# A change to a kernel

A Trainium2 kernel in Tile for eight cores. Each change is traced through the code before it is run; then its result is given, and at the end why.

## The inputs

From the reference program:

~~~python
D_MODEL = 1024
BATCH = 1
SEQ = 2048
DEPTH = 1
GRID_W = 64
CTX_LEN = 256
N_HEADS = 16
N_KV_HEADS = 4
HEAD_DIM = D_MODEL // N_HEADS
Q_GROUP = N_HEADS // N_KV_HEADS
WINDOW = 128
BLOCK = 128
ROPE_THETA = 10000.0
N_POOL_GROUPS = 4
POOL_WINDOWS = (2, 4, 8, 16)
POOL_WIDTH = D_MODEL // 2
POOL_GROUP_DIM = POOL_WIDTH // N_POOL_GROUPS
Q_WIDTH = N_HEADS * HEAD_DIM
KV_WIDTH = N_KV_HEADS * HEAD_DIM
N_BRANCHES = 2
GATE_WIDTH = N_BRANCHES * D_MODEL
IN_WIDTH = Q_WIDTH + 2 * KV_WIDTH + POOL_WIDTH + GATE_WIDTH
D_FF = 4 * D_MODEL
N_MOD = 6
ALPHA = (2.0 * DEPTH) ** 0.25
BETA = (8.0 * DEPTH) ** -0.25
LN_EPS = 1e-6
NEG_INF = -1e30
kernel_name = "hybrid_pool_swa_dit_block"
_first_inputs = setup_float32
_narrow_inputs = setup_float32
~~~

The reference program's inputs, by name, type and shape, before any split over the cores:

~~~text
x: bfloat16 [1, 2048, 1024]
c: bfloat16 [1, 1024]
ctx: bfloat16 [1, 256, 1024]
c_ctx: bfloat16 [1024]
w_ada: bfloat16 [1, 1024, 6144]
b_ada: bfloat16 [1, 6144]
w_in: bfloat16 [1, 1024, 4096]
w_attn_branch: bfloat16 [1, 1024, 1024]
w_pool: bfloat16 [1, 4, 128, 256]
pool_scale: bfloat16 [1, 1024]
attn_sink: bfloat16 [1, 16]
w_out: bfloat16 [1, 1024, 1024]
ln1_g: bfloat16 [1, 1024]
ln1_b: bfloat16 [1, 1024]
w_mlp_in: bfloat16 [1, 1024, 4096]
w_mlp_out: bfloat16 [1, 4096, 1024]
ln2_g: bfloat16 [1, 1024]
ln2_b: bfloat16 [1, 1024]
~~~

## The kernel

This version passes the check below.

~~~python
import math
import ml_dtypes
import numpy as np
import concourse.bass as bass
from concourse import mybir
from concourse.libnrt import PhysicalAddress, get_dma_mask_from_physical, logical_to_physical_core_id
F32 = mybir.dt.float32
BF = mybir.dt.bfloat16
ACT = mybir.ActivationFunctionType
OP = mybir.AluOpType
ET = mybir.EngineType
D = 1024
ALPHA = 2.0 ** 0.25
EPS = 1e-6
NC = 8
ROWS = 256
GROUPS = [list(range(NC))]
def input_shard_spec():
    rows = (None, ("core_a", "core_b", "hbm"), None)
    return {"x": rows, "ctx": rows}
def _tables():
    bf = ml_dtypes.bfloat16
    d = np.arange(128) % 64
    half, dd = d // 32, d % 32
    inv = 1.0 / (10000.0 ** ((dd % 16) / 16.0))
    sign = np.where(dd < 16, -1.0, 1.0)
    cs = np.zeros((NC, 128, 2, ROWS), np.float64)
    for p in range(NC):
        pos = np.arange(ROWS) + p * ROWS
        coord = np.where(half[:, None] == 0, (pos // 64)[None], (pos % 64)[None])
        ang = coord * inv[:, None]
        cs[p, :, 0] = np.cos(ang)
        cs[p, :, 1] = np.sin(ang) * sign[:, None]
    sq = np.zeros((128, 2, 128))
    sq[:, 0] = np.eye(128)
    partner = np.where(dd < 16, np.arange(128) + 16, np.arange(128) - 16)
    sq[partner, 1, np.arange(128)] = 1.0
    j, i = np.arange(128)[:, None], np.arange(128)[None]
    mk = np.zeros((NC, 128, 2, 2, 128))
    mk[:, :, :, 0] = (j >= i)[None, :, None]
    mk[:, :, :, 1] = (j <= i)[None, :, None]
    mk[0, :, 0, 0] = 0.0
    mk[NC - 1, :, 1, 1] = 0.0
    ic = np.zeros((NC, 4, ROWS))
    t = np.arange(2048)
    for g, w in enumerate((2, 4, 8, 16)):
        cnt = np.clip(t + w // 2, 0, 2048) - np.clip(t - w // 2, 0, 2048)
        ic[:, g] = (1.0 / cnt).reshape(NC, ROWS)
    fl = np.ones((NC, 2))
    fl[0, 0] = 0.0
    fl[NC - 1, 1] = 0.0
    one = np.zeros((NC, 2, 128))
    one[4:, 0] = 1.0
    one[4:6, 1] = 1.0
    return dict(
        cs=cs.astype(bf), sq=sq.astype(bf), mk=mk.astype(bf), ic=ic.astype(bf),
        fl=fl.astype(np.float32), one=one.astype(bf),
    )
def kernel(tc, ins, outs):
    nc = tc.nc
    out = outs[0]
    T = {k: nc.inline_tensor(v, name="tbl_" + k) for k, v in _tables().items()}
    x, ctx = ins["x"], ins["ctx"]
    w_ada, w_in = ins["w_ada"][0], ins["w_in"][0]
    w_ab, w_pool, w_out = ins["w_attn_branch"][0], ins["w_pool"][0], ins["w_out"][0]
    w1, w2 = ins["w_mlp_in"][0], ins["w_mlp_out"][0]
    from contextlib import ExitStack
    es = ExitStack()
    with es:
        const = es.enter_context(tc.sbuf_pool(name="const", bufs=1))
        ring = es.enter_context(tc.sbuf_pool(name="ring", bufs=10))
        small = es.enter_context(tc.sbuf_pool(name="small", bufs=4))
        mid = es.enter_context(tc.sbuf_pool(name="mid", bufs=1))
        psum = es.enter_context(tc.psum_pool(name="psum", bufs=4))
        psz = es.enter_context(tc.psum_pool(name="psz", bufs=1))
        def acc(name="acc"):
            return psum.tile([128, 512], F32, name=name, tag="acc")
        pid = nc.sync.partition_id()
        wz = const.tile([128, 256], BF, name="wz")
        nc.vector.memset(wz[:], 0.0)
        x_both = const.tile([128, 2, D], BF, name="x_both")
        x_own = [x_both[:, i, :] for i in range(2)]
        cT = [const.tile([128, 8], BF, name=f"cT{i}") for i in range(2)]
        nc.scalar.dma_start(out=x_both[:], in_=x[0].rearrange("(n p) d -> p n d", p=128))
        nc.scalar.dma_start(out=cT[0][:], in_=ins["c"][0].rearrange("(p j) -> p j", j=8))
        nc.scalar.dma_start(out=cT[1][:], in_=ins["c_ctx"].rearrange("(p j) -> p j", j=8))
        wa_v = w_ada.rearrange("(p j) n -> p j n", j=8)
        wa1 = ring.tile([128, 8, 512], BF, name="wa1", tag="ring")
        nc.sync.dma_start(out=wa1[:, :, 0:256], in_=wa_v[:, :, bass.ds(pid * 256, 256)])
        sq = const.tile([128, 2, 128], BF, name="sq")
        nc.sync.dma_start(out=sq[:], in_=T["sq"][:])
        b_ada = ins["b_ada"]
        bada1 = const.tile([1, 256], BF, name="bada1")
        nc.sync.dma_start(out=bada1[:], in_=b_ada[0:1, bass.ds(pid * 256, 256)])
        one = const.tile([1, 2, 128], BF, name="one")
        nc.sync.dma_start(out=one[:], in_=T["one"][bass.ds(pid, 1)])
        ident = sq[:, 0, :]
        att_cm = tc.sbuf_pool(name="att", bufs=1)
        att = att_cm.__enter__()
        early_cm = tc.sbuf_pool(name="early", bufs=1)
        early = early_cm.__enter__()
        cx = early.tile([32, D], BF, name="cx")
        w_in_v = w_in.rearrange("(k p) n -> p k n", p=128)
        w_k = early.tile([128, 8, 256], BF, name="w_k")
        w_v = [early.tile([128, 4, 256], BF, name=f"w_v{i}") for i in range(2)]
        nc.sync.dma_start(out=w_k[:], in_=w_in_v[:, :, 1024:1280])
        nc.sync.dma_start(out=w_v[0][:], in_=w_in_v[:, 0:4, 1280:1536])
        first = tc.manual_schedule(engines={ET.PE, ET.DVE, ET.Activation})
        first.__enter__()
        ones = const.tile([128, 2], BF, name="ones")
        nc.vector.memset(ones[:], 1.0)
        mhalf = const.tile([128, 1], F32, name="mhalf")
        nc.vector.memset(mhalf[:], -0.5)
        def warm(n):
            for _ in range(n):
                w_ = acc("warm")
                nc.tensor.matmul(w_[:, 0:256], wz[:, 0:128], wz[:], start=True, stop=True)
        th = small.tile([128, 2, 8], F32, name="th", bufs=1)
        nc.scalar.activation(th[:, 0, 0:1], wz[:, 0:1], ACT.Tanh)
        sc = const.tile([128, 8, 2], BF, name="sc")
        thx = small.tile([128, 2, 8], F32, name="thx", bufs=1)
        for i in range(2):
            nc.scalar.activation(th[:, i, :], cT[i][:], ACT.Tanh, scale=0.5)
        m1 = const.tile([128, 2, 2], F32, name="m1")
        g1all = const.tile([128, 8, 4], F32, name="g1all")
        def mod_cols(ps, w, n, ncol, bias, flag):
            for c in range(n):
                o_ = ps[:, c * ncol:c * ncol + ncol]
                cc_ = slice(c * 128, c * 128 + 128)
                nc.tensor.matmul(o_, bias[0:1, cc_], ones[0:1, 0:ncol], start=True, stop=False)
                nc.tensor.matmul(o_, flag, ones[0:1, 0:ncol], start=False, stop=False)
                for j in range(8):
                    nc.tensor.matmul(o_, w[:, j, cc_], sc[:, j, 0:ncol], start=False, stop=(j == 7))
        def mod1_send():
            pm = acc("pm1")
            mod_cols(pm, wa1, 2, 2, bada1, one[0:1, 0, :])
            add = nc.scalar.activation(m1[:].rearrange("p a b -> p (a b)"), pm[:, 0:4], ACT.Copy)
            with tc.collective(replica_groups=GROUPS, shared_outs=[g1all[:]], sems=1) as cc:
                inc = cc.remote_dma_broadcast_einops(g1all[:], m1[:].rearrange("p a b -> p (a b)"), remote_sem=cc.sems[0], repeat="R p f -> S p R f")
                cc.wait_inc(cc.sems[0], inc, acquire=[g1all[:]])
            return add
        def bn(src, n=128):
            st = small.tile([128, 2, 6], F32, name="st")[0:n]
            for h in range(2):
                nc.vector.bn_stats(st[:, h, :], src[:, h * 512:h * 512 + 512])
            return st
        def bn_end(st, n=128):
            mv = small.tile([128, 2], F32, name="mv")[0:n]
            ve = small.tile([128, 1], F32, name="ve")[0:n]
            rs = small.tile([128, 1], F32, name="rs")[0:n]
            nc.vector.bn_aggr(mv, st.rearrange("p a b -> p (a b)"))
            nc.vector.tensor_scalar(ve, mv[:, 1:2], EPS, None, OP.add)
            nc.gpsimd.tensor_tensor(rs, ve, mhalf[0:n], OP.pow)
            return mv, rs
        uO = [early.tile([128, ROWS], BF, name=f"uO{k}") for k in range(8)]
        def normalize(src, st):
            xn = early.tile([128, D], BF, name="xn", bufs=2)
            nc.vector.tensor_scalar(xn[:], src, st[0][:, 0:1], st[1], OP.subtract, OP.mult)
            return xn
        def transposes(xns):
            tps = [psum.tile([128, 4, ROWS], BF, name="tp", tag="acc") for _ in range(2)]
            for i, xn in enumerate(xns):
                for k in range(8):
                    nc.tensor.transpose(tps[k % 2][:, k // 2, i * 128:i * 128 + 128], xn[:, k * 128:k * 128 + 128], ident)
                warm(1 + i)
            return tps
        def modulate(tps, dst):
            for k in range(8):
                cl = slice(k % 2 * 2, k % 2 * 2 + 1)
                s_, b_ = g1all[:, 4 + k // 2, cl], g1all[:, k // 2, cl]
                if k % 2:
                    nc.scalar.activation(dst[k][:], tps[1][:, k // 2, :], ACT.Identity, bias=b_, scale=s_)
                else:
                    nc.vector.tensor_scalar(dst[k][:], tps[0][:, k // 2, :], s_, b_, OP.mult, OP.add)
        warm(27)
        st0 = bn_end(bn(x_own[0]))
        for i in range(2):
            nc.vector.scalar_tensor_tensor(thx[:, i, :], th[:, i, :], 1.0, cT[i][:], OP.add, OP.mult)
        nc.vector.tensor_scalar(sc[:].rearrange("p j c -> p c j"), thx[:], 0.5, None, OP.mult)
        jk = early.tile([128, D], BF, name="jk")
        sm = small.tile([128, 2], F32, name="sm", bufs=1)
        m_2 = small.tile([128, 1], F32, name="m_2", bufs=1)
        mv1 = small.tile([128, 1], F32, name="mv1", bufs=1)
        ve1 = small.tile([128, 1], F32, name="ve1", bufs=1)
        rs1 = small.tile([128, 1], F32, name="rs1", bufs=1)
        nc.scalar.activation(jk[:], x_own[1], ACT.Copy, accum_out=sm[:, 0:1])
        nc.scalar.activation(jk[:], x_own[1], ACT.Square, scale=1.0 / 32.0, accum_out=sm[:, 1:2])
        m1_add = mod1_send()
        nc.vector.tensor_scalar(mv1[:], sm[:, 0:1], 1.0 / D, None, OP.mult)
        nc.vector.tensor_tensor(m_2[:], mv1[:], mv1[:], OP.mult)
        nc.vector.scalar_tensor_tensor(ve1[:], sm[:, 1:2], EPS, m_2[:], OP.add, OP.subtract)
        nc.gpsimd.tensor_tensor(rs1[:], ve1[:], mhalf[:], OP.pow)
        st1 = (mv1[:], rs1[:])
        xn_o = [normalize(x_own[i], st) for i, st in enumerate((st0, st1))]
        def queue_after(inst, prev):
            tc.add_manual_dep(inst.ins, prev.ins.name, mybir.DependencyInfo(mybir.DependencyClass.NoSync, mybir.DependencyReason.DATA), reason="queue order")
            return inst
        first_load, hold = [], [m1_add]
        def load(dst, src):
            d = nc.sync.dma_start(out=dst, in_=src)
            if not first_load:
                tc.add_manual_dep(d.ins, hold[-1].ins.name, mybir.DependencyInfo(mybir.DependencyClass.Sync, mybir.DependencyReason.DATA), reason="after the exchange's source")
                first_load.append(d)
            else:
                queue_after(d, first_load[0])
            return d
        def load_ring(src, name):
            t = ring.tile([128, 8, 512], BF, name=name, tag="ring")
            load(t[:], src)
            return t
        def win(cols):
            return w_in.rearrange("(k p) n -> p k n", p=128)[:, :, cols]
        def load_g(i):
            return load_ring(win(slice(2048 + i * 512, 2560 + i * 512)), f"w_g{i}")
        def regroup(i, raw_q):
            t_ = ring.tile([128, 8, 512], BF, name=f"w_q{i}", tag="ring")
            for k in range(8):
                nc.vector.tensor_copy(t_[:, k, :].rearrange("p (j hh d) -> p hh j d", j=4, hh=2), raw_q[:, k, :].rearrange("p (hh j d) -> p hh j d", hh=2, j=4))
            return t_
        load(w_v[1][:], w_in_v[:, 4:8, 1280:1536])
        load(cx[:], ctx[0])
        w_p = load_ring(win(slice(1536, 2048)), "w_p")
        cs = const.tile([128, 2, ROWS], BF, name="cs")
        load(cs[:], T["cs"][bass.ds(pid, 1)])
        wa2 = load_ring(wa_v[:, :, bass.ds(pid * 512 + 2048, 512)], "wa2")
        bada2 = const.tile([1, 512], BF, name="bada2")
        load(bada2[:], b_ada[0:1, bass.ds(pid * 512 + 2048, 512)])
        w_g = [load_g(0), load_g(1)]
        warm(4)
        tp_o = transposes(xn_o)
        modulate(tp_o, uO)
        slab = [att.tile([128, 552], BF, name=f"slab{i}") for i in range(4)]
        sk = [s_[:, 0:256].rearrange("p (c t) -> p c t", c=2) for s_ in slab]
        sv = [s_[:, 256:520].rearrange("p (h e) -> p h e", h=4) for s_ in slab]
        sp_ = [s_[:, 520:552].rearrange("p (g t) -> p g t", g=4) for s_ in slab]
        vc = att.tile([128, 2, 4, 66], BF, name="vc")
        nc.vector.memset(vc[:, :, :, 64:66], 1.0)
        for i in (1, 2):
            nc.vector.memset(sv[i][:, :, 64:66], 1.0)
        qT = [att.tile([128, 2, 4, 128], BF, name=f"qT{i}") for i in range(2)]
        tg = [mid.tile([128, 4, ROWS], BF, name=f"tg{i}") for i in range(4)]
        NE = 272
        pe = att.tile([128, 4, NE], BF, name="pe")
        kvc = att.tile([128, 4, 32], BF, name="kvc")
        kvall = att.tile([128, 8, 4, 32], BF, name="kvall")
        uC = early.tile([128, 4, 2, 32], BF, name="uC")
        m2 = const.tile([128, 4], F32, name="m2")
        g2all = const.tile([128, 8, 4], F32, name="g2all")
        def proj2(lhs, rhs, name):
            ps = acc(name)
            for c in range(2):
                for k in range(8):
                    nc.tensor.matmul(ps[:, c * 256:c * 256 + 256], lhs(c, k), rhs(k), start=(k == 0), stop=(k == 7))
            return ps
        def v_proj(i):
            ps = acc("pv")
            for k in range(8):
                nc.tensor.matmul(ps[:, 0:256], uO[k][:, i * 128 - 128:i * 128], w_v[k // 4][:, k % 4, :], start=(k == 0), stop=(k == 7))
            nc.scalar.activation(sv[i][:, :, 0:64], ps[:, 0:256].rearrange("p (h d) -> p h d", h=4), ACT.Copy)
        def p_proj(g):
            ps = acc("pp")
            for k in range(8):
                nc.tensor.matmul(ps[:, 0:256], w_p[:, k, g * 128:g * 128 + 128], uO[k][:], start=(k == 0), stop=(k == 7))
            nc.scalar.activation(pe[:, g, 8:264], ps[:, 0:256], ACT.Copy)
        def rope_raw(ps):
            raw = att.tile([128, 512], BF, name="raw", bufs=3)
            nc.scalar.activation(raw[:], ps[:], ACT.Copy)
            return raw
        def rope_perm(raw):
            pp = acc("prm")
            nc.tensor.matmul(pp[:], sq[:, 1, :], raw[:], start=True, stop=True)
            return pp
        def rope_mix(raw, pp, cos, sin, split):
            t2 = att.tile([128, 512], BF, name="t2", bufs=2)
            nc.vector.tensor_tensor(split(raw[:]), split(raw[:]), cos, OP.mult)
            nc.vector.tensor_tensor(split(t2[:]), split(pp[:]), sin, OP.mult)
            return t2
        def gate_pair(i, parts=(0, 1, 2, 3), open_=[]):
            if parts[0] == 0:
                open_.append(acc("pg"))
            ps = open_[-1]
            for part in parts:
                c2, ks = part // 2, range(part % 2 * 4, part % 2 * 4 + 4)
                c = i * 2 + c2
                for k in ks:
                    nc.tensor.matmul(ps[:, c2 * 256:c2 * 256 + 256], w_g[c // 4][:, k, (c % 4) * 128:(c % 4) * 128 + 128], uO[k][:], start=(k == 0), stop=(k == 7))
            if parts[-1] == 3:
                nc.scalar.activation(tg[i // 2][:, i % 2 * 2:i % 2 * 2 + 2, :].rearrange("p c t -> p (c t)"), ps[:], ACT.Tanh, scale=0.5)
        pks = [acc("pk") for _ in range(2)]
        for k in range(8):
            for c in range(2):
                nc.tensor.matmul(pks[c][:, 0:256], w_k[:, k, c * 128:c * 128 + 128], uO[k][:], start=(k == 0), stop=(k == 7))
        raw_ko = att.tile([128, 512], BF, name="raw", bufs=3)
        for c in range(2):
            nc.scalar.activation(raw_ko[:, c * 256:c * 256 + 256], pks[c][:, 0:256], ACT.Copy)
        st_c = bn_end(bn(cx[:], n=32), n=32)
        xn_c = early.tile([32, D], BF, name="xn_c")
        nc.vector.tensor_scalar(xn_c[:], cx[:], st_c[0][:, 0:1], st_c[1], OP.subtract, OP.mult)
        for i in (1, 2):
            v_proj(i)
        tp_c = psum.tile([128, 4, 2, 32], BF, name="tp_c", tag="acc")
        for k in range(8):
            nc.tensor.transpose(tp_c[:, k // 2, k % 2, :], xn_c[:, k * 128:k * 128 + 128], sq[0:32, 0, 0:32])
        pp_ko = rope_perm(raw_ko)
        g1c = g1all[:].rearrange("p r (j c) -> p c r j", c=2)
        tcx = early.tile([128, 4, 2, 32], F32, name="tcx")
        nc.vector.tensor_tensor(tcx[:], tp_c[:], g1c[:, 1, 4:8].unsqueeze(3).to_broadcast([128, 4, 2, 32]), OP.mult)
        nc.vector.tensor_tensor(uC[:], tcx[:], g1c[:, 1, 0:4].unsqueeze(3).to_broadcast([128, 4, 2, 32]), OP.add)
        for g in range(4):
            p_proj(g)
            if g == 1:
                pc_ = acc("pkc")
                for ch in range(4):
                    for k in range(8):
                        nc.tensor.matmul(pc_[:, ch * 32:ch * 32 + 32], (w_k[:, k, :] if ch < 2 else w_v[k // 4][:, k % 4, :])[:, ch % 2 * 128:ch % 2 * 128 + 128], uC[:, k // 2, k % 2, :], start=(k == 0), stop=(k == 7))
                nc.scalar.activation(kvc[:].rearrange("p a b -> p (a b)"), pc_[:, 0:128], ACT.Copy)
        bc = lambda a: a.unsqueeze(1).to_broadcast([128, 2, 256])
        two = lambda v: v.rearrange("p (c t) -> p c t", c=2)
        t2 = rope_mix(raw_ko, pp_ko, bc(cs[:, 0]), bc(cs[:, 1]), two)
        for i in (1, 2):
            ts_ = slice(i * 128 - 128, i * 128)
            nc.vector.tensor_tensor(sk[i], two(raw_ko[:])[:, :, ts_], two(t2[:])[:, :, ts_], OP.add)
        nc.vector.tensor_copy(sp_[1], pe[:, :, 8:16])
        slab_done = nc.vector.tensor_copy(sp_[2], pe[:, :, 256:264])
        del first_load[0]
        hold.append(slab_done)
        w_qr = [load_ring(win(slice(i * 512, i * 512 + 512)), f"w_qr{i}") for i in range(2)]
        mk = const.tile([128, 2, 2, 128], BF, name="mk")
        load(mk[:], T["mk"][bass.ds(pid, 1)])
        sink = const.tile([128, 16], F32, name="sink")
        sinkb = const.tile([128, 16], BF, name="sinkb")
        load(sinkb[:], ins["attn_sink"][0:1, :].to_broadcast([128, 16]))
        pm2 = acc("pm2")
        mod_cols(pm2, wa2, 4, 1, bada2, one[0:1, 1, :])
        nc.vector.tensor_copy(m2[:], pm2[:, 0:4])
        with tc.collective(replica_groups=GROUPS, shared_outs=[kvall[:], g2all[:], slab[0][:], slab[3][:]], sems=3) as cc:
            flat = "p a b -> p (a b)"
            for arm in tc.SwitchCoreId([ET.Pool]):
                r = arm.logical % NC
                phys = [logical_to_physical_core_id(arm.logical - r + i, arm.node_id_4) for i in range(NC)]
                mask = 0xFFFF
                for p in phys:
                    mask &= get_dma_mask_from_physical(p, phys[0])
                inc0 = cc.remote_dma_broadcast_einops(kvall[:].rearrange("p r a b -> p r (a b)"), kvc[:].rearrange(flat), remote_sem=cc.sems[0], repeat="R p f -> S p R f")
                for dst, src, to in ((slab[3], slab[1], (r + NC - 1) % NC), (slab[0], slab[2], (r + 1) % NC)):
                    a_ = PhysicalAddress.from_phys(phys[to])
                    cc.remote_dma(dst[:], src[:], remote_sem=cc.sems[2], pid=a_.pnc, routing_id=arm.pa.rid, dma_engine_mask=mask)
                inc1 = cc.remote_dma_broadcast_einops(g2all[:], m2[:], remote_sem=cc.sems[1], repeat="R p f -> S p R f")
                cc.wait_inc(cc.sems[0], inc0, acquire=[kvall[:]])
                cc.wait_inc(cc.sems[2], 2 * mask.bit_count(), acquire=[slab[0][:], slab[3][:]])
                cc.wait_inc(cc.sems[1], inc1, acquire=[g2all[:]])
        def vc_rows():
            vcp = psum.tile([128, 2, 2, 128], BF, name="vcp", tag="acc")
            for i in range(2):
                for v in range(2):
                    nc.tensor.transpose(vcp[:, i, v, :], kc[:, 2 + v, i * 128:i * 128 + 128], ident)
            nc.vector.tensor_copy(vc[:, :, :, 0:64], vcp[:].rearrange("p i v (b d) -> p i (v b) d", b=2))
        csq = cs[:].unsqueeze(2).to_broadcast([128, 2, 2, 256])
        def q_part(kp, jj, c, open_=[]):
            if c == 0:
                open_.append(acc("pq"))
            ps = open_[-1]
            cq = slice((jj * 2 + c) * 128, (jj * 2 + c) * 128 + 128)
            for k in range(8):
                nc.tensor.matmul(ps[:, c * 256:c * 256 + 256], w_q[kp][:, k, cq], uO[k][:], start=(k == 0), stop=(k == 7))
            if c == 1:
                raws[kp, jj] = rope_raw(ps)
        raws, q_done = {}, []
        def q_fin(kp, jj):
            raw = raws[kp, jj]
            pp = rope_perm(raw)
            jt = lambda v: v.rearrange("p (j t) -> p j t", j=2)
            t2 = rope_mix(raw, pp, csq[:, 0], csq[:, 1], jt)
            s4 = lambda v: v.rearrange("p (j t q) -> p t j q", j=2, t=2)
            q_done.append(nc.vector.tensor_tensor(qT[kp][:, :, jj * 2:jj * 2 + 2, :], s4(raw[:]), s4(t2[:]), OP.add))
        gate_pair(0)
        gate_pair(1)
        kvt = att.tile([128, 4, 8, 32], BF, name="kvt")
        nc.vector.tensor_copy(kvt[:].rearrange("p c r t -> p r c t"), kvall[:])
        kc = kvt[:].rearrange("p c r t -> p c (r t)")
        w_q = [regroup(0, w_qr[0])]
        gate_pair(2)
        vc_rows()
        nc.vector.tensor_scalar(sink[:], sinkb[:], 80.0, None, OP.min)
        nc.scalar.activation(sink[:], sink[:], ACT.Exp)
        w_q.append(regroup(1, w_qr[1]))
        gate_pair(3)
        for jj in range(2):
            for c in range(2):
                q_part(0, jj, c)
        q_part(1, 0, 0)
        q_fin(0, 0)
        q_part(1, 0, 1)
        q_fin(0, 1)
        q_part(1, 1, 0)
        q_part(1, 1, 1)
        first.__exit__(None, None, None)
        second = tc.manual_schedule(engines={ET.PE})
        second.__enter__()
        fl = const.tile([128, 2], F32, name="fl")
        load(fl[:], T["fl"][bass.ds(pid, 1)].to_broadcast([128, 2]))
        ic = const.tile([128, 4, ROWS], BF, name="ic")
        load(ic[:].rearrange("p g t -> p (g t)"), T["ic"][bass.ds(pid, 1)].rearrange("o g t -> o (g t)").to_broadcast([128, 4 * ROWS]))
        w_g.append(load_g(2))
        w_g.append(load_g(3))
        w_pl = const.tile([128, 4, 256], BF, name="w_pl")
        load(w_pl[:], w_pool.rearrange("g c d -> c g d"))
        ps_col = const.tile([128, 8], BF, name="ps_col")
        load(ps_col[:], ins["pool_scale"][0].rearrange("(k p) -> p k", p=128))
        w_abt = [load_ring(w_ab.rearrange("(k p) n -> p k n", p=128)[:, :, i * 512:i * 512 + 512], f"w_ab{i}") for i in range(2)]
        w_ot = [load_ring(w_out.rearrange("(k p) n -> p k n", p=128)[:, :, i * 512:i * 512 + 512], f"w_o{i}") for i in range(2)]
        lnb = {}
        for nm in ("ln1_g", "ln1_b", "ln2_g", "ln2_b"):
            lnb[nm] = const.tile([128, D], BF, name=nm)
            load(lnb[nm][:], ins[nm][0:1, :].to_broadcast([128, D]))
        attnT = [[mid.tile([128, 4, 128], BF, name=f"attnT{t}{h}") for h in range(2)] for t in range(2)]
        ao = [mid.tile([128, 16, 64], BF, name=f"ao{t}") for t in range(2)]
        den = att.tile([128, 2, 16], F32, name="den")
        rec = att.tile([128, 2, 16], F32, name="rec")
        s2 = att.tile([128, 4, NE], BF, name="s2")
        s4 = att.tile([128, 3, NE], BF, name="s4")
        pooled = mid.tile([128, 4, ROWS], BF, name="pooled")
        psf = const.tile([128, 8], F32, name="psf")
        g2bf = const.tile([128, 8, 4], BF, name="g2bf")
        gb = const.tile([128, 2, D], BF, name="gb")
        def pooling():
            queue_after(nc.vector.tensor_scalar(pe[:, :, 0:8], sp_[0], fl[:, 0:1], None, OP.mult), q_done[-1])
            queue_after(nc.vector.tensor_scalar(pe[:, :, 264:272], sp_[3], fl[:, 1:2], None, OP.mult), q_done[-1])
            nc.vector.tensor_tensor(s2[:, :, 0:271], pe[:, :, 0:271], pe[:, :, 1:272], OP.add)
            nc.vector.tensor_tensor(pooled[:, 0, :], s2[:, 0, 7:263], ic[:, 0, :], OP.mult)
            nc.vector.tensor_tensor(s4[:, :, 0:269], s2[:, 1:4, 0:269], s2[:, 1:4, 2:271], OP.add)
            nc.vector.tensor_tensor(pooled[:, 1, :], s4[:, 0, 6:262], ic[:, 1, :], OP.mult)
            nc.vector.tensor_tensor(s2[:, 2:4, 0:265], s4[:, 1:3, 0:265], s4[:, 1:3, 4:269], OP.add)
            nc.vector.tensor_tensor(pooled[:, 2, :], s2[:, 2, 4:260], ic[:, 2, :], OP.mult)
            nc.vector.tensor_tensor(s4[:, 2, 0:257], s2[:, 3, 0:257], s2[:, 3, 8:265], OP.add)
            nc.vector.tensor_tensor(pooled[:, 3, :], s4[:, 2, 0:256], ic[:, 3, :], OP.mult)
            q_done.append(nc.vector.tensor_tensor(pooled[:], pooled[:], pe[:, :, 8:264], OP.subtract))
        def mod2_use(gi):
            if gi == 0:
                queue_after(nc.vector.tensor_copy(g2bf[:], g2all[:]), q_done[-1])
            r0, f = ((0, 0.5 / ALPHA), (6, 1.0 / ALPHA))[gi]
            for h in range(2):
                pb = psz.tile([128, 2, 512], F32, name="pbz", tag="z", bufs=2)[:, 0, :] if gi else acc("pb")[:]
                for c in range(4):
                    nc.tensor.matmul(pb[:, c * 128:c * 128 + 128], g2bf[:, r0 + h, c:c + 1].to_broadcast([128, 128]), ident, start=True, stop=True)
                dst = gb[:, gi, h * 512:h * 512 + 512]
                if gi:
                    nc.scalar.activation(dst, pb, ACT.Copy, scale=f)
                else:
                    q_done.append(queue_after(nc.vector.tensor_scalar(dst, pb, f, None, OP.mult), q_done[-1]))
        def pool_gate(c):
            nc.vector.tensor_scalar(tg[2 + c // 4][:, c % 4, :], tg[2 + c // 4][:, c % 4, :], 1.0, psf[:, c:c + 1], OP.add, OP.mult)
        def pool_out(c2):
            pl = acc("ppl")
            for c1 in range(2):
                c = c2 * 2 + c1
                nc.tensor.matmul(pl[:, c1 * 256:c1 * 256 + 256], w_pl[:, c // 2, (c % 2) * 128:(c % 2) * 128 + 128], pooled[:, c // 2, :], start=True, stop=True)
            d_ = tg[2 + c2 // 2][:, c2 % 2 * 2:c2 % 2 * 2 + 2, :].rearrange("p c t -> p (c t)")
            nc.vector.tensor_tensor(d_, pl[:], d_, OP.mult)
        def psf_cast():
            queue_after(nc.vector.tensor_copy(psf[:], ps_col[:]), q_done[-1])
        def scores(t, kp, kt):
            sps = psz.tile([128, 2, 512], F32, name="sps", tag="z", bufs=2)
            for b in range(2):
                sl = slice(b * 64, b * 64 + 64)
                if kt < 3:
                    kk = sk[t + kt][sl, kp, :]
                else:
                    kk = kc[sl, kp, (kt - 3) * 128:(kt - 3) * 128 + 128]
                nc.tensor.matmul(sps[:, b, :], kk, qT[kp][sl, t].rearrange("p j q -> p (j q)"), start=True, stop=True)
            pt_ = att.tile([128, 2, 512], BF, name="pt_", bufs=8)
            nc.scalar.activation(pt_[:], sps[:], ACT.Exp, scale=0.125)
            if kt in (0, 2):
                mv_ = pt_[:].rearrange("p b (j q) -> p (b j) q", j=4)
                mb = mk[:, t, kt // 2, :].unsqueeze(1).to_broadcast([128, 8, 128])
                eng = nc.vector if t == kp == 1 and kt == 2 else nc.gpsimd
                eng.tensor_tensor(mv_, mv_, mb, OP.mult)
            return pt_
        ao_done = []
        def scale_wo(i, ks, prev=None):
            for k in ks:
                queue_after(nc.vector.tensor_tensor(w_ot[i][:, k, :], w_ot[i][:, k, :], gb[:, 0, i * 512:i * 512 + 512], OP.mult), prev or ao_done[-1])
        def v_of(t, kt, kv, n):
            return sv[t + kt][:, kv, 0:n] if kt < 3 else vc[:, kt - 3, kv, 0:n]
        def weighted(t, kp, b, pts):
            kv = kp * 2 + b
            pa = acc("pa")
            for j in range(4):
                for n, kt in enumerate(KTS):
                    nc.tensor.matmul(pa[:, j * 65:j * 65 + 65], pts[kt][:, b, j * 128:j * 128 + 128], v_of(t, kt, kv, 65), start=(n == 0), stop=(n == 4))
            pav = pa[:, 0:260].rearrange("p (j e) -> p j e", j=4)
            hs = slice(kv * 4, kv * 4 + 4)
            nc.vector.tensor_tensor(den[:, t, hs], pav[:, :, 64], sink[:, hs], OP.add)
            nc.vector.tensor_scalar(ok[:, t, hs], pav[:, :, 64], 1e25, None, OP.is_le)
            nc.vector.scalar_tensor_tensor(okb[:, t, hs], den[:, t, hs], 1e-25, ok[:, t, hs], OP.is_ge, OP.mult)
            nc.vector.reciprocal(rec[:, t, hs], den[:, t, hs])
            ao_done.append(None)
            ao_done[-1] = nc.vector.tensor_tensor(ao[t][:, hs, :], pav[:, :, 0:64], rec[:, t, hs].unsqueeze(2).to_broadcast([128, 4, 64]), OP.mult)
        KTS = (0, 2, 1, 3, 4)
        from functools import partial
        ok = att.tile([128, 2, 16], F32, name="ok")
        okb = att.tile([128, 2, 16], BF, name="okb")
        n_ok = att.tile([1, 1], mybir.dt.int32, name="n_ok")
        def count_ok():
            pc = acc("pc")
            nc.tensor.matmul(pc[0:1, 0:32], ones[:, 0:1], okb[:].rearrange("p t h -> p (t h)"), start=True, stop=True)
            with nc.allow_low_precision(reason="a sum of ones, exact in int32"):
                nc.vector.tensor_reduce(n_ok[:], pc[0:1, 0:32], axis=mybir.AxisListType.X, op=OP.add)
        def q_fins():
            q_fin(1, 0)
            q_fin(1, 1)
            pooling()
        def q_fins():
            q_fin(1, 0)
            q_fin(1, 1)
            pooling()
        gq = [partial(gate_pair, i, (h,)) for i in (4, 5, 6) for h in range(4)]
        pe_fill = [q_fins] + gq[0:6] + [partial(mod2_use, 0)] + gq[6:]
        dve_fill = {(1, 0, 4): (0, range(4)), (1, 1, 0): (0, range(4, 8)), (1, 1, 3): (1, range(4))}
        def next_fill(n=1):
            for _ in range(n):
                if pe_fill:
                    pe_fill.pop(0)()
        prev = None
        for kp in range(2):
            for t in range(2):
                pts = {}
                for n, kt in enumerate(KTS):
                    pts[kt] = scores(t, kp, kt)
                    if n == 1 and prev is not None:
                        weighted(*prev[:2], 0, prev[2])
                    elif n == 2 and prev is not None:
                        weighted(*prev[:2], 1, prev[2])
                    else:
                        next_fill()
                    if (kp, t, n) in dve_fill:
                        scale_wo(*dve_fill[kp, t, n])
                prev = (t, kp, pts)
        weighted(*prev[:2], 0, prev[2])
        weighted(*prev[:2], 1, prev[2])
        next_fill(100)
        gate_pair(7, (0, 1))
        count_ok()
        psf_cast()
        for c in range(6):
            pool_gate(c)
        pool_out(0)
        pool_out(1)
        gate_pair(7, (2, 3))
        early_cm.__exit__(None, None, None)
        n_val = nc.values_load(n_ok[0:1, 0:1], min_val=0, max_val=4096)
        with tc.sbuf_pool(name="again", bufs=1) as again, tc.If(n_val < 4096):
            mbias = again.tile([128, 2, 2, 128], F32, name="mbias")
            for t in range(2):
                for i in range(2):
                    pm_ = psum.tile([128, 128], BF, name="pm_", tag="acc")
                    nc.tensor.transpose(pm_[:], mk[:, t, i, :], ident)
                    nc.vector.tensor_scalar(mbias[:, t, i, :], pm_[:], 1.0, 1e30, OP.subtract, OP.mult)
            sraw = again.tile([128, 16], F32, name="sraw")
            nc.vector.tensor_copy(sraw[:], sinkb[:])
            qs = again.tile([128, 2, 2, 128], BF, name="qs")
            with tc.For_i(0, 4, hint_engines=()) as j:
                for kp in range(2):
                    nc.vector.tensor_copy(qs[:, kp], qT[kp][:, :, bass.ds(j, 1), :].rearrange("p t o q -> p t (o q)"))
                for t, kp, b in [(t, kp, b) for t in range(2) for kp in range(2) for b in range(2)]:
                    kv, sl = kp * 2 + b, slice(b * 64, b * 64 + 64)
                    hd = bass.ds(j + kv * 4, 1)
                    sps = psz.tile([128, 2, 512], F32, name="sag", tag="z", bufs=2)
                    q_ = qs[sl, kp, t, :]
                    for n in range(3):
                        nc.tensor.matmul(sps[:, 0, n * 128:n * 128 + 128], q_, sk[t + n][sl, kp, :], start=True, stop=True)
                    nc.tensor.matmul(sps[:, 1, 0:256], q_, kc[sl, kp, :], start=True, stop=True)
                    sa = again.tile([128, 640], F32, name="sa", bufs=2)
                    nc.scalar.activation(sa[:, 0:384], sps[:, 0, 0:384], ACT.Copy, scale=0.125)
                    nc.scalar.activation(sa[:, 384:640], sps[:, 1, 0:256], ACT.Copy, scale=0.125)
                    for i in range(2):
                        nc.vector.tensor_tensor(sa[:, i * 256:i * 256 + 128], sa[:, i * 256:i * 256 + 128], mbias[:, t, i, :], OP.add)
                    mx = again.tile([128, 4], F32, name="mx", bufs=2)
                    nc.vector.tensor_reduce(mx[:, 0:1], sa[:], axis=mybir.AxisListType.X, op=OP.max)
                    nc.vector.tensor_tensor(mx[:, 0:1], mx[:, 0:1], sraw[:, hd], OP.max)
                    nc.vector.tensor_scalar(mx[:, 1:2], mx[:, 0:1], -1.0, None, OP.mult)
                    pr = again.tile([128, 640], BF, name="pr", bufs=2)
                    dn = again.tile([128, 2], F32, name="dn", bufs=2)
                    nc.scalar.activation(pr[:], sa[:], ACT.Exp, bias=mx[:, 1:2], accum_out=dn[:, 0:1])
                    nc.scalar.activation(dn[:, 1:2], sraw[:, hd], ACT.Exp, bias=mx[:, 1:2])
                    nc.vector.tensor_tensor(dn[:, 0:1], dn[:, 0:1], dn[:, 1:2], OP.add)
                    nc.vector.reciprocal(dn[:, 1:2], dn[:, 0:1])
                    tpp = psum.tile([128, 5, 128], BF, name="tpp", tag="acc")
                    for kt in range(5):
                        nc.tensor.transpose(tpp[:, kt, :], pr[:, kt * 128:kt * 128 + 128], ident)
                    prT = again.tile([128, 5, 128], BF, name="prT", bufs=2)
                    nc.vector.tensor_copy(prT[:], tpp[:])
                    po = acc("po")
                    for kt in range(5):
                        nc.tensor.matmul(po[:, 0:64], prT[:, kt, :], v_of(t, kt, kv, 64), start=(kt == 0), stop=(kt == 4))
                    nc.vector.tensor_scalar(ao[t][:, hd, :].rearrange("p o d -> p (o d)"), po[:, 0:64], dn[:, 1:2], None, OP.mult)
        att_cm.__exit__(None, None, None)
        late = es.enter_context(tc.sbuf_pool(name="late", bufs=1, reuse_waits="tile"))
        mT = [[mid.tile([128, 4, 128], BF, name=f"mT{t}{f}") for f in range(2)] for t in range(2)]
        x1 = [late.tile([128, D], BF, name=f"x1_{t}") for t in range(2)]
        u2T = [[late.tile([128, 128], BF, name=f"u2T{t}{k}") for k in range(8)] for t in range(2)]
        tps = {}
        def attn_t(t):
            tps = [psum.tile([128, 4, 128], BF, name="tpa", tag="acc") for _ in range(2)]
            for k in range(8):
                nc.tensor.transpose(tps[k // 4][:, k % 4, :], ao[t][:, 2 * k:2 * k + 2, :].rearrange("p h d -> p (h d)"), ident)
            nc.scalar.activation(attnT[t][0][:], tps[0][:], ACT.Copy)
            q_done.append(nc.vector.tensor_copy(attnT[t][1][:], tps[1][:]))
        def merge(t, f):
            tcol = slice(t * 128, t * 128 + 128)
            pa = acc("pad")
            for c4 in range(4):
                for k in range(8):
                    nc.tensor.matmul(pa[:, c4 * 128:c4 * 128 + 128], w_abt[f][:, k, c4 * 128:c4 * 128 + 128], attnT[t][k // 4][:, k % 4, :], start=(k == 0), stop=(k == 7))
            ma = mid.tile([128, 4, 128], BF, name="ma", bufs=2)
            nc.vector.scalar_tensor_tensor(ma[:], tg[f][:, :, tcol], 1.0, pa[:].rearrange("p (c t) -> p c t", c=4), OP.add, OP.mult)
            nc.vector.tensor_tensor(mT[t][f][:], ma[:], tg[2 + f][:, :, tcol], OP.add)
        def out_start(t, n, ks, zs):
            if ks[0] == 0:
                nc.tensor.matmul(zs[n], ident, x_own[t][:, n * 512:n * 512 + 512], start=True, stop=False)
            for k in ks:
                nc.tensor.matmul(zs[n], mT[t][k // 4][:, k % 4, :], w_ot[n][:, k, :], start=False, stop=(k == 7))
        def out_norm(t, zs):
            st = small.tile([128, 2, 6], F32, name="st2")
            for h in range(2):
                nc.vector.bn_stats(st[:, h, :], zs[h])
            mv = small.tile([128, 2], F32, name="mv2")
            ve = small.tile([128, 1], F32, name="ve2")
            rs = small.tile([128, 1], F32, name="rs2")
            nc.vector.bn_aggr(mv[:], st[:].rearrange("p a b -> p (a b)"))
            nc.vector.tensor_scalar(ve[:], mv[:, 1:2], EPS / ALPHA ** 2, None, OP.add)
            nc.gpsimd.tensor_tensor(rs[:], ve[:], mhalf[:], OP.pow)
            hc = [slice(h * 512, h * 512 + 512) for h in range(2)]
            onf = [late.tile([128, 512], F32, name=f"onf{h}", bufs=1) for h in range(2)]
            for h in range(2):
                nc.vector.scalar_tensor_tensor(onf[h][:], zs[h], mv[:, 0:1], lnb["ln1_g"][:, hc[h]], OP.subtract, OP.mult)
            st_ = small.tile([128, 2, 6], F32, name="st")
            for h in range(2):
                nc.vector.scalar_tensor_tensor(x1[t][:, hc[h]], onf[h][:], rs[:], lnb["ln1_b"][:, hc[h]], OP.mult, OP.add)
                nc.vector.bn_stats(st_[:, h, :], x1[t][:, hc[h]])
            mv = small.tile([128, 2], F32, name="mv")
            ve = small.tile([128, 1], F32, name="ve")
            rs = small.tile([128, 1], F32, name="rs")
            nc.vector.bn_aggr(mv[:], st_[:].rearrange("p a b -> p (a b)"))
            nc.vector.tensor_scalar(ve[:], mv[:, 1:2], EPS, None, OP.add)
            nc.gpsimd.tensor_tensor(rs[:], ve[:], mhalf[:], OP.pow)
            xn2 = late.tile([128, D], BF, name="xn2", bufs=2)
            q_done.append(nc.vector.tensor_scalar(xn2[:], x1[t][:], mv[:, 0:1], rs[:], OP.subtract, OP.mult))
            return xn2
        def acc_bf(name):
            return psum.tile([128, 8, 128], BF, name=name, tag="acc")
        def to_u2(t, xn2):
            tps = [psum.tile([128, 4, 128], BF, name="tp2", tag="acc") for _ in range(2)]
            for k in range(8):
                nc.tensor.transpose(tps[k % 2][:, k // 2, :], xn2[:, k * 128:k * 128 + 128], ident)
            for k in range(8):
                if k % 2:
                    nc.scalar.activation(u2T[t][k][:], tps[1][:, k // 2, :], ACT.Identity, bias=g2all[:, 2 + k // 4, k % 4:k % 4 + 1], scale=g2all[:, 4 + k // 4, k % 4:k % 4 + 1])
                else:
                    nc.vector.tensor_scalar(u2T[t][k][:], tps[0][:, k // 2, :], g2all[:, 4 + k // 4, k % 4:k % 4 + 1], g2all[:, 2 + k // 4, k % 4:k % 4 + 1], OP.mult, OP.add)
        attn_t(0)
        attn_t(1)
        pool_gate(6)
        pool_gate(7)
        pool_out(2)
        pool_out(3)
        merge(0, 0)
        merge(0, 1)
        merge(1, 0)
        scale_wo(1, range(4, 8), q_done[-1])
        z0 = [psz.tile([128, 2, 512], F32, name="z1", tag="z", bufs=2)[:, 0, :] for n in range(2)]
        for n in range(2):
            out_start(0, n, range(8), z0)
        xn2_0 = out_norm(0, z0)
        merge(1, 1)
        w1t = [load_ring(w1.rearrange("(k p) n -> p k n", p=128)[:, :, i * 512:i * 512 + 512], f"w1_{i}") for i in range(8)]
        hTs = [late.tile([128, 32, 128], BF, name=f"hT{t}", tag=f"hT{t}") for t in range(2)]
        w2v = w2.rearrange("(s k p) n -> s p k n", s=8, p=128)
        w2t = []
        for i in range(8):
            t_ = ring.tile([128, 4, 1024], BF, name=f"w2_{i}", tag="ring")
            load(t_[:], w2v[i])
            w2t.append(t_)
        def scale_w2(i):
            for k in range(4):
                queue_after(nc.vector.tensor_tensor(w2t[i][:, k, :], w2t[i][:, k, :], gb[:, 1, :], OP.mult), q_done[-1])
        def mlp_in(i, t, parts=(0, 1), open_=[]):
            if parts[0] == 0:
                open_.append(acc("ph"))
            ph = open_[-1]
            for c4 in range(parts[0] * 2, parts[-1] * 2 + 2):
                for k in range(8):
                    nc.tensor.matmul(ph[:, c4 * 128:c4 * 128 + 128], w1t[i][:, k, c4 * 128:c4 * 128 + 128], u2T[t][k][:], start=(k == 0), stop=(k == 7))
            if parts[-1] == 1:
                rl = late.tile([128, 512], BF, name="rl", bufs=3)
                nc.scalar.activation(rl[:], ph[:], ACT.Relu)
                v = rl[:].rearrange("p (c t) -> p c t", c=4)
                nc.vector.tensor_tensor(hTs[t][:, i * 4:i * 4 + 4, :], v, v, OP.mult)
        z1 = [acc("z1")[:] for n in range(2)]
        for n in range(2):
            out_start(1, n, range(4), z1)
        out_start(1, 0, range(4, 8), z1)
        to_u2(0, xn2_0)
        mod2_use(1)
        out_start(1, 1, range(4, 8), z1)
        xn2_1 = out_norm(1, z1)
        for i in range(3):
            mlp_in(i, 0)
        mlp_in(3, 0, (0,))
        to_u2(1, xn2_1)
        mlp_in(3, 0, (1,))
        for i in range(4):
            mlp_in(i, 1)
        for i in range(4, 8):
            mlp_in(i, 0)
            mlp_in(i, 1)
        for i in range(8):
            scale_w2(i)
        def to_rank0(pieces, stores):
            with tc.collective(replica_groups=GROUPS, shared_outs=[ga for ga, _ in pieces], sems=len(pieces), alternate_barrier_sems=True) as cc:
                for arm in tc.SwitchCoreId([ET.Pool, ET.SP]):
                    r = arm.logical % NC
                    base = arm.logical - r
                    phys = [logical_to_physical_core_id(base + i, arm.node_id_4) for i in range(NC)]
                    masks = [get_dma_mask_from_physical(p, phys[0]) for p in phys]
                    dst = PhysicalAddress.from_phys(phys[0])
                    for i, (ga, og) in enumerate(pieces):
                        cc.remote_dma(ga[:, r, :], og[:], remote_sem=cc.sems[i], pid=dst.pnc, routing_id=arm.pa.rid, dma_engine_mask=masks[r])
                    if r == 0:
                        for i, ((ga, _), dst_) in enumerate(zip(pieces, stores)):
                            cc.wait_inc(cc.sems[i], sum(m.bit_count() for m in masks), acquire=[ga])
                            nc.sync.dma_start(out=dst_, in_=ga)
        ov = out[0].rearrange("(r t p) d -> t p r d", r=8, t=2)
        quarter = [slice(i * 256, i * 256 + 256) for i in range(4)]
        for t in range(2):
            zt = [acc("z2") for n in range(3)]
            cols = (slice(0, 512), quarter[2], quarter[3])
            zq = [zt[0][:, 0:256], zt[0][:, 256:512], zt[1][:, 0:256], zt[2][:, 0:256]]
            st = small.tile([128, 4, 6], F32, name="st4")
            for n in range(3):
                z_ = zt[n][:, 0:512 if n == 0 else 256]
                nc.tensor.matmul(z_, ident, x1[t][:, cols[n]], start=True, stop=False)
                for kf in range(32):
                    nc.tensor.matmul(z_, hTs[t][:, kf, :], w2t[kf // 4][:, kf % 4, cols[n]], start=False, stop=(kf == 31))
                for q in ((0, 1), (2,), (3,))[n]:
                    nc.vector.bn_stats(st[:, q, :], zq[q])
            mv = small.tile([128, 2], F32, name="mv2")
            nc.vector.bn_aggr(mv[:], st[:].rearrange("p a b -> p (a b)"))
            ve = small.tile([128, 1], F32, name="ve2")
            rs = small.tile([128, 1], F32, name="rs2")
            nc.vector.tensor_scalar(ve[:], mv[:, 1:2], EPS / ALPHA ** 2, None, OP.add)
            nc.gpsimd.tensor_tensor(rs[:], ve[:], mhalf[:], OP.pow)
            onf = late.tile([128, 512], F32, name="onf0", bufs=1)
            nc.vector.scalar_tensor_tensor(onf[:], zt[0][:], mv[:, 0:1], lnb["ln2_g"][:, 0:512], OP.subtract, OP.mult)
            nm_ = small.tile([128, 1], F32, name="nmr2")
            nc.vector.scalar_tensor_tensor(nm_[:], mv[:, 0:1], -1.0, rs[:], OP.mult, OP.mult)
            pieces = []
            for q in range(4):
                og = late.tile([128, 256], BF, name=f"og{q}", bufs=1)
                if q < 2:
                    nc.vector.scalar_tensor_tensor(og[:], onf[:, quarter[q]], rs[:], lnb["ln2_b"][:, quarter[q]], OP.mult, OP.add)
                else:
                    on = late.tile([128, 256], BF, name="on", bufs=2)
                    nc.scalar.activation(on[:], zq[q], ACT.Identity, bias=nm_[:], scale=rs[:])
                    nc.vector.tensor_tensor(on[:], on[:], lnb["ln2_g"][:, quarter[q]], OP.mult)
                    nc.vector.tensor_tensor(og[:], on[:], lnb["ln2_b"][:, quarter[q]], OP.add)
                if t == 0 and q % 2 == 0:
                    gah = ring.tile([128, 8, 512], BF, name=f"ga{t}{q}", tag="ring")
                ga = gah[:, :, q % 2 * 256:q % 2 * 256 + 256] if t == 0 else ring.tile([128, 8, 256], BF, name=f"ga{t}{q}", tag="ring")[:]
                pieces.append((ga, og))
            to_rank0(pieces, [ov[t, :, :, quarter[q]] for q in range(4)])
        second.__exit__(None, None, None)
~~~

## The check

Each version is built for the chip and then run in the instruction-level simulator with its race detector on. The run must end, and the outputs must be finite and agree with the reference within bounds. A version can fail by a data race, a semaphore race, a deadlock, NaN or inf, wrong values, a read of memory that it has not written, or a refusal by the build. The simulator fills memory that was never written with NaN and refuses most reads of bytes that still belong to an earlier tile. Tile gives a tile its slot at its first write; tiles of one tag take their slots in the order in which the code first writes them, while other ready work may be reordered; a deadlock over slots is found when the kernel is built.

## Change 1, to the kernel above

~~~diff
--- before.py
+++ after.py
@@ -185,12 +185,12 @@
         rs1 = small.tile([128, 1], F32, name="rs1", bufs=1)
         nc.scalar.activation(jk[:], x_own[1], ACT.Copy, accum_out=sm[:, 0:1])
         nc.scalar.activation(jk[:], x_own[1], ACT.Square, scale=1.0 / 32.0, accum_out=sm[:, 1:2])
-        m1_add = mod1_send()
         nc.vector.tensor_scalar(mv1[:], sm[:, 0:1], 1.0 / D, None, OP.mult)
         nc.vector.tensor_tensor(m_2[:], mv1[:], mv1[:], OP.mult)
         nc.vector.scalar_tensor_tensor(ve1[:], sm[:, 1:2], EPS, m_2[:], OP.add, OP.subtract)
         nc.gpsimd.tensor_tensor(rs1[:], ve1[:], mhalf[:], OP.pow)
         st1 = (mv1[:], rs1[:])
+        m1_add = mod1_send()
         xn_o = [normalize(x_own[i], st) for i, st in enumerate((st0, st1))]
         def queue_after(inst, prev):
             tc.add_manual_dep(inst.ins, prev.ins.name, mybir.DependencyInfo(mybir.DependencyClass.NoSync, mybir.DependencyReason.DATA), reason="queue order")
@@ -202,7 +202,8 @@
                 tc.add_manual_dep(d.ins, hold[-1].ins.name, mybir.DependencyInfo(mybir.DependencyClass.Sync, mybir.DependencyReason.DATA), reason="after the exchange's source")
                 first_load.append(d)
             else:
-                queue_after(d, first_load[0])
+                queue_after(d, first_load[-1])
+                first_load.append(d)
             return d
         def load_ring(src, name):
             t = ring.tile([128, 8, 512], BF, name=name, tag="ring")
@@ -322,7 +323,7 @@
             nc.vector.tensor_tensor(sk[i], two(raw_ko[:])[:, :, ts_], two(t2[:])[:, :, ts_], OP.add)
         nc.vector.tensor_copy(sp_[1], pe[:, :, 8:16])
         slab_done = nc.vector.tensor_copy(sp_[2], pe[:, :, 256:264])
-        del first_load[0]
+        del first_load[:]
         hold.append(slab_done)
         w_qr = [load_ring(win(slice(i * 512, i * 512 + 512)), f"w_qr{i}") for i in range(2)]
         mk = const.tile([128, 2, 2, 128], BF, name="mk")
@@ -606,6 +607,8 @@
                 nc.tensor.transpose(tps[k // 4][:, k % 4, :], ao[t][:, 2 * k:2 * k + 2, :].rearrange("p h d -> p (h d)"), ident)
             nc.scalar.activation(attnT[t][0][:], tps[0][:], ACT.Copy)
             q_done.append(nc.vector.tensor_copy(attnT[t][1][:], tps[1][:]))
+        tg1 = mid.tile([128, 4, 128], BF, name="tg1")
+        nc.scalar.activation(tg1[:], tg[1][:, :, 128:256], ACT.Copy, bias=1.0)
         def merge(t, f):
             tcol = slice(t * 128, t * 128 + 128)
             pa = acc("pad")
@@ -613,8 +616,14 @@
                 for k in range(8):
                     nc.tensor.matmul(pa[:, c4 * 128:c4 * 128 + 128], w_abt[f][:, k, c4 * 128:c4 * 128 + 128], attnT[t][k // 4][:, k % 4, :], start=(k == 0), stop=(k == 7))
             ma = mid.tile([128, 4, 128], BF, name="ma", bufs=2)
-            nc.vector.scalar_tensor_tensor(ma[:], tg[f][:, :, tcol], 1.0, pa[:].rearrange("p (c t) -> p c t", c=4), OP.add, OP.mult)
-            nc.vector.tensor_tensor(mT[t][f][:], ma[:], tg[2 + f][:, :, tcol], OP.add)
+            pav = pa[:].rearrange("p (c t) -> p c t", c=4)
+            eng = nc.gpsimd if t == f == 1 else nc.vector
+            if t == f == 1:
+                nc.scalar.activation(ma[:], pav, ACT.Copy)
+                eng.tensor_tensor(ma[:], tg1[:], ma[:], OP.mult)
+            else:
+                eng.scalar_tensor_tensor(ma[:], tg[f][:, :, tcol], 1.0, pav, OP.add, OP.mult)
+            eng.tensor_tensor(mT[t][f][:], ma[:], tg[2 + f][:, :, tcol], OP.add)
         def out_start(t, n, ks, zs):
             if ks[0] == 0:
                 nc.tensor.matmul(zs[n], ident, x_own[t][:, n * 512:n * 512 + 512], start=True, stop=False)
@@ -657,7 +666,8 @@
                 if k % 2:
                     nc.scalar.activation(u2T[t][k][:], tps[1][:, k // 2, :], ACT.Identity, bias=g2all[:, 2 + k // 4, k % 4:k % 4 + 1], scale=g2all[:, 4 + k // 4, k % 4:k % 4 + 1])
                 else:
-                    nc.vector.tensor_scalar(u2T[t][k][:], tps[0][:, k // 2, :], g2all[:, 4 + k // 4, k % 4:k % 4 + 1], g2all[:, 2 + k // 4, k % 4:k % 4 + 1], OP.mult, OP.add)
+                    q_done.append(None)
+                    q_done[-1] = nc.vector.tensor_scalar(u2T[t][k][:], tps[0][:, k // 2, :], g2all[:, 4 + k // 4, k % 4:k % 4 + 1], g2all[:, 2 + k // 4, k % 4:k % 4 + 1], OP.mult, OP.add)
         attn_t(0)
         attn_t(1)
         pool_gate(6)
@@ -695,7 +705,8 @@
                 rl = late.tile([128, 512], BF, name="rl", bufs=3)
                 nc.scalar.activation(rl[:], ph[:], ACT.Relu)
                 v = rl[:].rearrange("p (c t) -> p c t", c=4)
-                nc.vector.tensor_tensor(hTs[t][:, i * 4:i * 4 + 4, :], v, v, OP.mult)
+                eng = nc.gpsimd if t == 0 and i < 4 else nc.vector
+                eng.tensor_tensor(hTs[t][:, i * 4:i * 4 + 4, :], v, v, OP.mult)
         z1 = [acc("z1")[:] for n in range(2)]
         for n in range(2):
             out_start(1, n, range(4), z1)
~~~

### Trace

1. The hunks in order.
- `m1_add = mod1_send()` moves below the four lines producing `rs1`. It touches `pm1` (tag "acc"), `m1`, `g1all` and one semaphore.
- `load` chains each sync DMA behind the previous one, and `del first_load[:]` empties the list. This touches the ring slots and the sync queue.
- New tile `tg1`, [128,4,128] bf16 in `mid`, 1024 B per partition, is written by ScalarE from `tg[1][:, :, 128:256]`.
- `merge(1,1)` becomes a ScalarE copy out of PSUM, then two GpSimd operations.
- `to_u2` records its VectorE writes in `q_done`.
- `mlp_in` with t = 0, i = 0..3 squares on GpSimd.

2. Can the moved send close a cycle or reverse a manual order? `mod1_send` has matmuls, one ScalarE copy and the exchange, but no VectorE operation. The four lines passed over are three VectorE operations and one GpSimd `pow`. PE, ScalarE and VectorE each keep their own sequence. On GpSimd, `rs1` now precedes the exchange. It needs `ve1`, from `sm`, from the two `jk` activations, and those read only `x_own[1]`. Nothing there reads `g1all`. `hold = [m1_add]` still follows the assignment, so the first load still gets its Sync edge.

3. The load chain, first batch: `w_v[1]`, `cx`, `w_p`, `cs`, `wa2`, `bada2`, `w_g0`, `w_g1`. Ring slots are `wa1`=1, `w_p`=2, `wa2`=3, `w_g0`=4, `w_g1`=5, all fresh. The first waits for `m1_add`, whose inputs `wa1`, `bada1`, `one` and `cT` are issued outside `load`. No load waits for a later one.

4. After the delete the list is empty, so `w_qr0` takes the Sync edge to `slab_done` through `hold[-1]`. `slab_done` needs `pe`, from `uO` and from `w_p`, which the first batch supplied. `w_qr0`, `w_qr1` take slots 6 and 7, and `mk` and `sinkb` follow without a ring slot. `regroup` writes `w_q0` and `w_q1` into 8 and 9. Emptying the list leaves `first_load[-1]` inside the new batch.

5. Could strict order put a blocked load ahead of one that its release needs? In chain order, with the tile each one replaces if the slots come free in the order of their first writes:
- `w_g2` takes slot 10; `w_g3` replaces `wa1`, done with `pm1`.
- `w_ab0`, `w_ab1` replace `w_p` and `wa2`, read by `p_proj` and `pm2`.
- `w_o0`, `w_o1` replace `w_g0` and `w_g1`, last read by `gate_pair(1)` and `gate_pair(3)`.
- `w1_0`..`w1_3` replace `w_qr0`, `w_qr1`, `w_q0`, `w_q1`; the q projections end inside the first manual region and need no later load.
- `w1_4`, `w1_5` replace `w_g2`, `w_g3`, ending with `gate_pair(7, (2, 3))`.
- `w1_6`, `w1_7` replace `w_ab0`, `w_ab1`, ending with `merge(1,0)` and `merge(1,1)`.
- `w2_0`, `w2_1` replace `w_o0`, `w_o1`, ending with `out_start(1, ...)`.
- `w2_2`..`w2_7` replace `w1_0`..`w1_5`; the last reader of `w1_5` is `mlp_in(5, 1)`, which needs no `w2`.
Every release depends only on earlier loads. `fl`, `ic`, `w_pl`, `ps_col` and the `lnb` tiles are ahead of their consumers and wait on no slot. Each edge points backwards in program order, so the chain alone adds no cycle. It is a NoSync queue edge and carries no data claim, so the absence of completion order between DMAs on one queue costs nothing here.

6. `tg1`: who writes its source? `gate_pair(2)` and `gate_pair(3)` write `tg[1]` by `tg[i // 2]`, both in the first region. `pool_gate` and `pool_out` alter only `tg[2]` and `tg[3]`. Columns 128:256 are `tcol` for t = 1, and the shape [128,4,128] matches. The ScalarE page states `out = func(scale * in + bias)`, so Copy with bias 1.0 gives tanh + 1, the quantity the old fused operation formed. It is rounded to bf16, as is the copied `pa`: relative errors of order 2^-9 in a product already rounded to bf16. The Trainium skill does not say that Copy rejects an immediate bias.

7. Is `merge(1,1)` legal on GpSimd? `pav` is PSUM, but its only reader there is `nc.scalar.activation(ma[:], pav, ACT.Copy)`. The following operations name `tg1`, `ma`, `tg[3]` and `mT[1][1]`, all SBUF. The Trainium skill's PSUM page forbids GpSimd any PSUM operand, and none is given. Shapes are all [128,4,128]. The other three merges keep `scalar_tensor_tensor` on VectorE. `ma` is written by ScalarE before the in-place product, and Tile tracks the dependency; the elementwise partitions also stay with the same GpSimd core.

8. `mT[1][1]` is read by `out_start(1, n, range(4, 8), z1)`, after `merge(1,1)` on PE. The GpSimd sum waits for `pool_out(3)` writing `tg[3]`, issued before all merges. `pa` is released after the ScalarE copy, so an "acc" slot returns without waiting for GpSimd.

9. The squares: `rl` is SBUF bf16 with three buffers, `hTs` is SBUF. For i = 0, 1, 2 three `rl` tiles are filled; the fourth relu, i = 3, waits for square 0 on GpSimd. Could GpSimd be stuck? `out_norm(1)` places its two `pow` operations earlier in the code. Square 3 needs `mlp_in(3, 0, (1,))`, which PE runs after `to_u2(1, xn2_1)`, which needs the second `pow`. Putting square 3 first would break a dependency path through PE's fixed order. Squares 0..2 need only `u2T[0]`. In the If/For region there is no GpSimd work from this change. For i = 4..7 and for t = 1, VectorE squares as before. The z2 matmuls read `hTs` under tracked dependencies, including both writers.

10. `q_done`: the `None` placeholder is replaced in the same statement pair, and the right side does not call `queue_after`. The only later use is `scale_w2`, now behind `u2T[1][6]`. Does that write need `w2`? It needs `xn2_1`'s transposes, which PE reaches before any z2 matmul, so no loop forms. The order is NoSync on one engine, VectorE to VectorE.

11. Space: mid becomes 8192 + 4096 + 4096 + 2048 + 4096 + 2048 + 1024 = 25600 B. Ring is 81920, const about 26 KiB, att about 41 KiB, early 24064 B, small about 2 KiB. The peak is near 197 KiB against about 208 usable, well outside 5 KiB. `late`, about 39 KiB, replaces att and early.

12. Weighing: no unordered access, unwritten read, slot cycle or illegal operand was found. The riskiest new access is GpSimd in `merge(1,1)`, closed by `nc.scalar.activation(ma[:], pav, ACT.Copy)`, which takes the PSUM read away from it. What remains is whether the builder accepts `bias=1.0` with Copy, and the strict load chain, which steps 3 to 5 carry through. The forecast is a pass.

Verdict before the run: it passes the check (chance of passing: 85 in 100).

### Result

The version deadlocked.

~~~text
concourse.bass_interp.DeadlockException: Deadlock detected!
Tile tg1_5173 (needed by I-5174, InstActivation from kernel.py::611) is waiting for a slot of tag 'tg1' (without tag= or offset=, a tile's tag is its name) of pool 'mid' (bufs=1); all of that tag's slots are held by tg1_338.
Tile w2_0_5422 (needed by I-5423, InstDMACopy from kernel.py::200) is waiting for a slot of tag 'ring' of pool 'ring' (bufs=10); all of that tag's slots are held by w1_0_5404, w1_1_5406, w1_2_5408, w1_3_5410, w1_4_5412, w1_5_5414, w1_6_5416, w1_7_5418, w_o0_4339, w_o1_4341.
If the tiles on a line above must be live at the same time, raise bufs= for their tag or give some of them another tag.
Core 0, ins I-5402, InstTensorTensor from kernel.py::623 deadlocked waiting for instruction I-5174, InstActivation from kernel.py::611 to complete in instruction I-5402
Core 0, ins I-5403, InstTensorTensor from kernel.py::626 deadlocked waiting for instruction I-5402, InstTensorTensor from kernel.py::623 to complete in instruction I-5403
Core 0, ins I-5425, InstDMACopy from kernel.py::200 deadlocked waiting for instruction I-5423, InstDMACopy from kernel.py::200 to start in instruction I-5425
Core 0, ins I-5427, InstDMACopy from kernel.py::200 deadlocked waiting for instruction I-5425, InstDMACopy from kernel.py::200 to start in instruction I-5427
Core 0, ins I-5450, InstMatmult from kernel.py::631 deadlocked waiting for instruction I-5403, InstTenso
~~~

## Trying a fix

The first line is the root: `tg1_5173`, written by I-5174 (line 611), asks for the only buffer of tag 'tg1' in `mid`, held by `tg1_338`. Without `tag=`, a name is the tag, and `tg = [mid.tile(..., name=f"tg{i}") ...]` already names `tg[1]` "tg1". The change's `name="tg1"` therefore asks for that slot. The old tile cannot leave it: the waiting copy itself reads `tg[1]`, and `merge(0, 1)` reads it later. I-5402 and I-5403 are the product and sum of `merge(1, 1)`. The `out_start(1, ...)` matmuls need that sum, so `w_o0_4339` and `w_o1_4341` stay, `w2_0_5422` gets no ring slot, and the chained loads I-5425 and I-5427 wait. The message is cut at I-5450. Both tiles must be live, so the new one needs its own tag; the other names added or kept in `mid` do not collide.

~~~diff
--- before.py
+++ after.py
@@ -608,5 +608,5 @@
             nc.scalar.activation(attnT[t][0][:], tps[0][:], ACT.Copy)
             q_done.append(nc.vector.tensor_copy(attnT[t][1][:], tps[1][:]))
-        tg1 = mid.tile([128, 4, 128], BF, name="tg1")
+        tg1 = mid.tile([128, 4, 128], BF, name="tg1_plus")
         nc.scalar.activation(tg1[:], tg[1][:, :, 128:256], ACT.Copy, bias=1.0)
         def merge(t, f):
~~~

With its own tag the copy gets a fresh slot, so `merge(1, 1)` can finish and release the output weights, after which the load chain moves. The separate slot adds 1024 B per partition: `mid` is 25600 B and the peak about 197 KiB of 208. A fault behind this one remains possible, in Copy with bias 1.0 or in the GpSimd squares, but the printed dependencies show no further cycle. A pass is likely. Chance of passing: 88 in 100.

The patched version passed the check.

The run confirms that the name was the whole fault for the check: with only the tag changed, Copy with `bias=1.0`, the strict load chain and the GpSimd operations all pass, though the patched version was not run on a chip. The patch cures the fault. It adds no order and gives up no overlap and no part of the change; its price is 1024 B per partition in `mid`. A tag of its own is not the only way, as the try puts it: the message also offers a higher `bufs=` for the shared tag, which was not run.

## Why change 1 failed

What decides the case is the rule in the message: a tile without `tag=` or `offset=` takes its name as its tag, and tiles of one tag share that tag's buffers, here one. A slot passes on only after the last use of the tile in it, so with one buffer a tile whose first write reads its namesake waits for itself. Before the change, `tg[1]` was the only tile of its tag in `mid`, and `merge(1, 1)` read it directly, so nothing asked for its slot.

On a chip. The build stops while the instructions are being ordered, so no program exists and nothing reaches a chip.

The trace in hindsight. Step 6 went wrong. It asked "who writes its source?" and closed on shapes and values, while quoting the very buffer whose name collides. It took `tg1` for a fresh tile without looking for that name in pool `mid`. Step 11 made the same assumption by adding 1024 B to `mid`: under a shared tag with one buffer the tile would add nothing. The 25600 B that it counts is right for the patched version.

The printed `name=f"tg{i}"` with i = 1, beside `name="tg1"` in the same pool and neither with a `tag=`, shows the shared slot; the source operand of the new activation shows that the old tile is still live.

Step 5 followed the ring's releases correctly, but took `merge(1,1)` as able to finish. Step 8 likewise followed `mT[1][1]` without asking whether `tg1` could be written. Step 12's "no ... slot cycle" rested on these. The ring line of the message is a consequence and no fault of the load chain, which the patched version keeps.

To carry over. When a change adds a tile to a pool, expand every name in that pool, f-strings included, and compare: tiles placed without `offset=` share slots when their tags are equal, whether a tag comes from `tag=` or, without it, from the name. With `bufs=1`, a tile whose first write reads its namesake can never get the slot.
